# Expert job ordering in `route`: per-expert positions, job starts and the job table on VectorE and TensorE

A Trainium2 kernel in raw Bass, reviewed for correctness before it was run.

## The reference

~~~python
import math
import jax, jax.numpy as jnp
from jax import lax
import numpy as np
D_MODEL = 1024
BATCH = 1
SEQ = 1024
DEPTH = 1
N_META = 16
BLK = 128
WINDOW = 128
ROPE_THETA = 10000.0
EPS = 1e-6
NEG_INF = -1e30
SWA_HQ = 8
SWA_HKV = 2
SWA_G = SWA_HQ // SWA_HKV
SWA_DH = 64
DIFF_H = 8
DIFF_DQ = 32
DIFF_DV = 2 * DIFF_DQ
IN_WIDTHS = (SWA_HQ * SWA_DH, SWA_HKV * SWA_DH, SWA_HKV * SWA_DH,
             DIFF_H * 2 * DIFF_DQ, DIFF_H * 2 * DIFF_DQ, DIFF_H * DIFF_DV)
IN_WIDTH = 2304
MIX_WIDTH = SWA_HQ * SWA_DH + DIFF_H * DIFF_DV
N_EXPERTS = 32
TOP_K = 4
D_FF = D_MODEL
SWIGLU_LIMIT = 7.0
SWIGLU_ALPHA = 1.702
MOE_BLK = 128
kernel_name = "hymba_swa_sink_diffattn_gptoss_moe"
def _rmsnorm(x, g, eps=EPS):
    xf = x.astype(jnp.float32)
    y = xf * lax.rsqrt(jnp.mean(xf * xf, axis=-1, keepdims=True) + eps)
    return (y * g.astype(jnp.float32)).astype(x.dtype)
def _rope(x, pos):
    d = x.shape[-1]
    inv = ROPE_THETA ** (-jnp.arange(0, d, 2, dtype=jnp.float32) / d)
    ang = pos.astype(jnp.float32)[:, None] * inv[None, :]
    cos = jnp.cos(ang)[None, :, None, :]
    sin = jnp.sin(ang)[None, :, None, :]
    xf = x.astype(jnp.float32)
    x1, x2 = xf[..., : d // 2], xf[..., d // 2:]
    out = jnp.concatenate([x1 * cos - x2 * sin, x2 * cos + x1 * sin], axis=-1)
    return out.astype(x.dtype)
def _band(t):
    pad = [(0, 0)] * t.ndim
    pad[1] = (1, 1)
    tp = jnp.pad(t, pad)
    return jnp.concatenate([tp[:, :-2], tp[:, 1:-1], tp[:, 2:]], axis=2)
def _swa_sink_attention(q, k, v, sink, pos):
    B, L = q.shape[0], q.shape[1]
    P = BLK - N_META
    nb = (L + P) // BLK
    front = ((0, 0), (P, 0), (0, 0), (0, 0))
    qb = jnp.pad(q, front).reshape(B, nb, BLK, SWA_HKV, SWA_G, SWA_DH)
    kb = jnp.pad(k, front).reshape(B, nb, BLK, SWA_HKV, SWA_DH)
    vb = jnp.pad(v, front).reshape(B, nb, BLK, SWA_HKV, SWA_DH)
    k_band, v_band = _band(kb), _band(vb)
    k_meta, v_meta = k[:, :N_META], v[:, :N_META]
    pb = jnp.concatenate([jnp.full((P,), -1, jnp.int32), pos]).reshape(nb, BLK)
    pbp = jnp.pad(pb, ((1, 1), (0, 0)), constant_values=-1)
    p_band = jnp.concatenate([pbp[:-2], pbp[1:-1], pbp[2:]], axis=1)
    band_ok = (p_band[:, None, :] >= N_META) & (jnp.abs(pb[:, :, None] - p_band[:, None, :]) <= WINDOW)
    scale = SWA_DH ** -0.5
    s_meta = jnp.einsum('bnqhgd,bkhd->bnhgqk', qb, k_meta, preferred_element_type=jnp.float32) * scale
    s_band = jnp.einsum('bnqhgd,bnkhd->bnhgqk', qb, k_band, preferred_element_type=jnp.float32) * scale
    s_band = jnp.where(band_ok[None, :, None, None], s_band, NEG_INF)
    s_sink = jnp.broadcast_to(sink.astype(jnp.float32).reshape(1, 1, SWA_HKV, SWA_G, 1, 1),
                              s_meta.shape[:-1] + (1,))
    probs = jax.nn.softmax(jnp.concatenate([s_meta, s_band, s_sink], axis=-1), axis=-1).astype(v.dtype)
    o = (jnp.einsum('bnhgqk,bkhd->bnqhgd', probs[..., :N_META], v_meta)
         + jnp.einsum('bnhgqk,bnkhd->bnqhgd', probs[..., N_META:N_META + 3 * BLK], v_band))
    return o.reshape(B, nb * BLK, SWA_HQ * SWA_DH)[:, P:]
def _diff_attention(q1, q2, k1, k2, v, lam):
    B, L = q1.shape[0], q1.shape[1]
    nq = -(-L // BLK)
    pad_q = ((0, 0), (0, nq * BLK - L), (0, 0), (0, 0))
    def to_blocks(t):
        return jnp.moveaxis(jnp.pad(t, pad_q).reshape(B, nq, BLK, DIFF_H, DIFF_DQ), 1, 0)
    scale = DIFF_DQ ** -0.5
    def one_block(qs):
        a, b = qs
        p1 = jax.nn.softmax(jnp.einsum('bqhd,bkhd->bhqk', a, k1, preferred_element_type=jnp.float32) * scale, axis=-1)
        p2 = jax.nn.softmax(jnp.einsum('bqhd,bkhd->bhqk', b, k2, preferred_element_type=jnp.float32) * scale, axis=-1)
        return jnp.einsum('bhqk,bkhd->bqhd', (p1 - lam * p2).astype(v.dtype), v)
    o = lax.map(one_block, (to_blocks(q1), to_blocks(q2)))
    return jnp.moveaxis(o, 0, 1).reshape(B, nq * BLK, DIFF_H, DIFF_DV)[:, :L]
def _clamped_swiglu(a):
    glu, lin = a[..., :D_FF], a[..., D_FF:]
    glu = jnp.minimum(glu, SWIGLU_LIMIT)
    lin = jnp.clip(lin, -SWIGLU_LIMIT, SWIGLU_LIMIT)
    return glu * jax.nn.sigmoid(SWIGLU_ALPHA * glu) * (lin + 1.0)
def _moe(h, w_router, b_router, w_mlp1, b_mlp1, w_mlp2, b_mlp2):
    T, D = h.shape
    logits = (h @ w_router + b_router).astype(jnp.float32)
    top_val, top_idx = lax.top_k(logits, TOP_K)
    gates = jax.nn.softmax(top_val, axis=-1)
    A = T * TOP_K
    flat_e = top_idx.reshape(A)
    flat_tok = jnp.arange(A, dtype=jnp.int32) // TOP_K
    flat_gate = gates.reshape(A)
    order = jnp.argsort(flat_e)
    e_sorted = flat_e[order]
    counts = jnp.bincount(flat_e, length=N_EXPERTS).astype(jnp.int32)
    padded = (counts + MOE_BLK - 1) // MOE_BLK * MOE_BLK
    pad_end = jnp.cumsum(padded)
    pad_start = pad_end - padded
    start = jnp.cumsum(counts) - counts
    dest = pad_start[e_sorted] + (jnp.arange(A, dtype=jnp.int32) - start[e_sorted])
    n_blocks = -(-A // MOE_BLK) + N_EXPERTS
    n_slots = n_blocks * MOE_BLK
    slot_tok = jnp.full((n_slots,), T, jnp.int32).at[dest].set(flat_tok[order])
    slot_gate = jnp.zeros((n_slots,), jnp.float32).at[dest].set(flat_gate[order])
    block_start = jnp.arange(n_blocks, dtype=jnp.int32) * MOE_BLK
    block_expert = jnp.minimum(jnp.searchsorted(pad_end, block_start, side='right'), N_EXPERTS - 1)
    h_ext = jnp.concatenate([h, jnp.zeros((1, D), h.dtype)], axis=0)
    xs = h_ext[slot_tok].reshape(n_blocks, MOE_BLK, D)
    def expert_block(args):
        xb, e = args
        a = xb @ w_mlp1[e] + b_mlp1[e]
        return _clamped_swiglu(a) @ w_mlp2[e] + b_mlp2[e]
    ys = lax.map(expert_block, (xs, block_expert)).reshape(n_slots, D)
    ys = ys * slot_gate[:, None].astype(ys.dtype)
    return jax.ops.segment_sum(ys, slot_tok, num_segments=T + 1)[:T]
def setup_inputs(seed: int = 0) -> dict:
    key = jax.random.key(seed)
    ks = jax.random.split(key, 24)
    f32 = jnp.float32
    def nrm(k, shape, s):
        return jax.random.normal(k, shape, f32) * s
    def gain(k, shape):
        return 1.0 + 0.05 * jax.random.normal(k, shape, f32)
    return {
        "x": nrm(ks[0], (BATCH, SEQ, D_MODEL), 1.0),
        "meta_tokens": nrm(ks[1], (N_META, D_MODEL), 1.0),
        "g_attn": gain(ks[2], (DEPTH, D_MODEL)),
        "w_in": nrm(ks[3], (DEPTH, D_MODEL, IN_WIDTH), D_MODEL ** -0.5),
        "g_q_swa": gain(ks[4], (DEPTH, SWA_DH)),
        "g_k_swa": gain(ks[5], (DEPTH, SWA_DH)),
        "g_q_diff": gain(ks[6], (DEPTH, DIFF_DQ)),
        "g_k_diff": gain(ks[7], (DEPTH, DIFF_DQ)),
        "sink_swa": nrm(ks[8], (DEPTH, SWA_HQ), 0.5),
        "lambda_q1": nrm(ks[9], (DEPTH, DIFF_DQ), 0.1),
        "lambda_k1": nrm(ks[10], (DEPTH, DIFF_DQ), 0.1),
        "lambda_q2": nrm(ks[11], (DEPTH, DIFF_DQ), 0.1),
        "lambda_k2": nrm(ks[12], (DEPTH, DIFF_DQ), 0.1),
        "g_diff_head": gain(ks[13], (DEPTH, DIFF_DV)),
        "w_out": nrm(ks[14], (DEPTH, MIX_WIDTH, D_MODEL), MIX_WIDTH ** -0.5),
        "g_ffn": gain(ks[15], (DEPTH, D_MODEL)),
        "w_router": nrm(ks[16], (DEPTH, D_MODEL, N_EXPERTS), D_MODEL ** -0.5),
        "b_router": nrm(ks[17], (DEPTH, N_EXPERTS), 0.01),
        "w_mlp1": nrm(ks[18], (DEPTH, N_EXPERTS, D_MODEL, 2 * D_FF), D_MODEL ** -0.5),
        "b_mlp1": nrm(ks[19], (DEPTH, N_EXPERTS, 2 * D_FF), 0.02),
        "w_mlp2": nrm(ks[20], (DEPTH, N_EXPERTS, D_FF, D_MODEL), D_FF ** -0.5),
        "b_mlp2": nrm(ks[21], (DEPTH, N_EXPERTS, D_MODEL), 0.02),
    }
def reference(x, meta_tokens, g_attn, w_in, g_q_swa, g_k_swa, g_q_diff, g_k_diff, sink_swa,
              lambda_q1, lambda_k1, lambda_q2, lambda_k2, g_diff_head, w_out, g_ffn,
              w_router, b_router, w_mlp1, b_mlp1, w_mlp2, b_mlp2):
    B = x.shape[0]
    meta = jnp.broadcast_to(meta_tokens.astype(x.dtype)[None], (B, N_META, D_MODEL))
    h = jnp.concatenate([meta, x], axis=1)
    L = h.shape[1]
    pos = jnp.arange(L, dtype=jnp.int32)
    offs = [0]
    for w in IN_WIDTHS:
        offs.append(offs[-1] + w)
    for l in range(DEPTH):
        lambda_init = 0.8 - 0.6 * math.exp(-0.3 * l)
        u = _rmsnorm(h, g_attn[l])
        proj = u @ w_in[l]
        qa, ka, va, qd, kd, vd = [proj[..., offs[i]:offs[i + 1]] for i in range(6)]
        qa = _rope(_rmsnorm(qa.reshape(B, L, SWA_HQ, SWA_DH), g_q_swa[l]), pos)
        ka = _rope(_rmsnorm(ka.reshape(B, L, SWA_HKV, SWA_DH), g_k_swa[l]), pos)
        va = va.reshape(B, L, SWA_HKV, SWA_DH)
        out_a = _swa_sink_attention(qa, ka, va, sink_swa[l], pos)
        qd = qd.reshape(B, L, DIFF_H, 2, DIFF_DQ)
        kd = kd.reshape(B, L, DIFF_H, 2, DIFF_DQ)
        q1 = _rope(_rmsnorm(qd[..., 0, :], g_q_diff[l]), pos)
        q2 = _rope(_rmsnorm(qd[..., 1, :], g_q_diff[l]), pos)
        k1 = _rope(_rmsnorm(kd[..., 0, :], g_k_diff[l]), pos)
        k2 = _rope(_rmsnorm(kd[..., 1, :], g_k_diff[l]), pos)
        vd = vd.reshape(B, L, DIFF_H, DIFF_DV)
        lam = (jnp.exp(jnp.sum(lambda_q1[l].astype(jnp.float32) * lambda_k1[l].astype(jnp.float32)))
               - jnp.exp(jnp.sum(lambda_q2[l].astype(jnp.float32) * lambda_k2[l].astype(jnp.float32)))
               + lambda_init)
        od = _diff_attention(q1, q2, k1, k2, vd, lam)
        out_b = (_rmsnorm(od, g_diff_head[l], 1e-5) * (1.0 - lambda_init)).reshape(B, L, DIFF_H * DIFF_DV)
        mixed = jnp.concatenate([out_a, out_b], axis=-1)
        h = h + mixed @ w_out[l]
        v = _rmsnorm(h, g_ffn[l]).reshape(B * L, D_MODEL)
        y = _moe(v, w_router[l], b_router[l], w_mlp1[l], b_mlp1[l], w_mlp2[l], b_mlp2[l])
        h = h + y.reshape(B, L, D_MODEL)
    return h[:, N_META:]
_drawn_inputs = setup_inputs
def setup_inputs(seed=0):
    import zlib
    import numpy as np
    out = dict(_drawn_inputs(seed))
    spreads = {}
    factors = {'g_q_swa': 5.522,
     'g_k_swa': 3.717,
     'sink_swa': 8.0,
     'lambda_q2': 3.492,
     'b_mlp1': 5.73,
     'b_mlp2': 6.584}
    for name, (base, spread) in spreads.items():
        noise = np.random.default_rng([zlib.crc32(name.encode()), seed]).standard_normal(out[name].shape)
        drawn = base * np.exp(spread * noise) if base else spread * noise
        out[name] = __import__('jax').numpy.asarray(drawn.astype(out[name].dtype))
    for name, factor in factors.items():
        out[name] = (out[name] * factor).astype(out[name].dtype)
    return out
~~~

## The kernel before

This version passed the check below.

Parts that the change does not touch are left out, as marked.

~~~python
import math
from contextlib import ExitStack
import numpy as np
import concourse.bass as bass
from concourse import mybir
F32 = mybir.dt.float32
F32R = mybir.dt.float32r
I32 = mybir.dt.int32
U32 = mybir.dt.uint32
ALU = mybir.AluOpType
ACT = mybir.ActivationFunctionType
AX = mybir.AxisListType
P = 128
D = 1024
KC = D // P
SEQ = 1024
NT = SEQ // P
N_META = 16
KEYS = SEQ + N_META
EPS = 1e-6
EPS_HEAD = 1e-5
HQ, HKV, DH = 8, 2, 64
G = HQ // HKV
HD, DQ, DV = 8, 32, 64
LAMBDA_INIT = 0.8 - 0.6 * math.exp(0.0)
QA, KA, VA, QD, KD, VD, IN_W = 0, 512, 640, 768, 1280, 1792, 2304
R_KA, R_QD, R_KD, R_W = 512, 640, 1152, 1664
RC = R_W // P
N_EXP, TOP_K = 32, 4
LIMIT, ALPHA = 7.0, 1.702
GLU_LIMIT = LIMIT / (1.0 + math.exp(-ALPHA * LIMIT))
CAP = SEQ
JOB = 2 * P
FEW = P // 2
MAX_JOBS = N_EXP + SEQ * TOP_K // JOB - 1
NJ = 64
NEG = -1e30
# ... lines 38 to 47 left out
def project(nc, a, v_all, qk_dram):
    with ExitStack() as ctx:
        sb = lambda n, s, d=F32: ctx.enter_context(nc.sbuf_tensor(n, s, d))
        used = []
        def sem(n):
            used.append(nc.alloc_semaphore(n + "_in"))
            return used[-1]
        T = NT + 1
        RAW, RING, GW = 4, 14, 512
        LATE = 2 * KC - RING
        groups = [(VD, VD + 512, None, 0, 0), (QD, QD + 512, R_QD, DQ, 0), (KD, KD + 512, R_KD, DQ, 1),
                  (QA, QA + 512, 0, DH, 0), (KA, KA + 256, R_KA, DH, 1)]
        NG = len(groups)
        rows = [P] * NT + [N_META]
        items = [(g, t) for g in range(NG) for t in range(T) if t < NT or groups[g][0] not in (QD, QA)]
        NI = len(items)
        first_of = [items.index((g, 0)) for g in range(NG)]
        last_of = [max(i for i in range(NI) if items[i][0] == g) for g in range(NG)]
        FH = first_of[1]
        NP = NG * KC
# ... lines 68 to 92 left out
        ptu = ctx.enter_context(nc.psum_tensor("ptu", [P, 2, 512], F32))
        ptq = ctx.enter_context(nc.psum_tensor("ptq", [P, 2, 512], F32))
        pp = ctx.enter_context(nc.psum_tensor("pp", [P, 4, 512], F32))
# ... lines 96 to 254 left out
        def _(dve):
            step = chained(dve, dve_chain)
            dve.memset(eps[:, :], EPS).then_inc(consts_set, 1)
            def norm(t):
# ... lines 259 to 264 left out
                dve.scalar_tensor_tensor(out=us[0:r, :], in0=xs[0:r, t % 2, :], scalar=rs[0:r, t:t + 1],
                                         in1=g_sb[0:r, :], op0=ALU.mult, op1=ALU.mult).then_inc(u_done, 1)
            def low_w(p):
                w = groups[p // KC][1] - groups[p // KC][0]
# ... lines 269 to 271 left out
            def low_u(t):
# ... lines 273 to 275 left out
                dve.tensor_tensor(ut_lo[:, :, n], ptu[:, :, :].rearrange("p b (c n) -> p (b c) n", n=P)[:, :, 0:r],
                                  ut_hi[:, :, n].bitcast(F32), ALU.subtract).then_inc(ulo_done, 1)
            def head_sums(i):
                r, w, d = heads(i)[0:3]
                h = i - FH
                dve.wait_ge(sq_done, h + 1)
                if h >= 1:
                    dve.wait_ge(hstd_done, h)
                dve.tensor_reduce(hs[0:r, 0:w // d], split_heads(sq[0:r, 0:w], d), AX.X, ALU.add).then_inc(hs_done, 1)
            def normalise(i):
                r, w, d = heads(i)[0:3]
# ... lines 287 to 291 left out
                dve.tensor_tensor(split_heads(qn[0:r, h % 2, 0:w], d), split_heads(pr[0:r, h % 2, 0:w], d),
                                  hr[0:r, 0:nh].unsqueeze(2).broadcast_to((r, nh, d)), ALU.mult).then_inc(qn_done, 1)
            def rotate(i):
                r, w, d, _, c = heads(i)
# ... lines 296 to 306 left out
                if h >= 2:
                    dve.wait_ge(qk_ps, h - 1)
                dve.tensor_tensor(o[:, :, 0, :], x[:, :, 0, :], y[:, :, 0, :], ALU.subtract).then_inc(ro_done, 1)
                dve.tensor_tensor(o[:, :, 1, :], x[:, :, 1, :], y[:, :, 1, :], ALU.add).then_inc(ro_done, 1)
            def low_qk(i):
# ... lines 312 to 316 left out
                dve.tensor_tensor(lo[:, h % 2, 0:w // P, 0:r], ptq[:, h % 2, 0:w].rearrange("p (c n) -> p c n", n=P)[:, :, 0:r],
                                  hi[:, h % 2, 0:w // P, 0:r].bitcast(F32), ALU.subtract).then_inc(lo_done, 1)
            norm(0)
            for p in range(2):
# ... lines 321 to 325 left out
            step(dve.tensor_scalar(gains[:, 0, :], gains[:, 0, :], DH ** -0.5, None, ALU.mult))
            dve.tensor_scalar(gaind[:, 0, :], gaind[:, 0, :], DQ ** -0.5, None, ALU.mult).then_inc(consts_set, 1)
            for m in range(NI + 5):
                if FH <= m - 4 < NI:
# ... lines 330 to 345 left out
        def _(pool):
            pool.wait_ge(consts_set, 2)
            pool.wait_ge(const_landed, 16 * 8)
            def squares(i):
# ... lines 350 to 354 left out
                if items[i][0] == NG - 1:
                    pool.tensor_copy(v_all[0:r, items[i][1], 0:128], pr[0:r, h % 2, 128:256])
                pool.tensor_tensor(sq[0:r, 0:w], pr[0:r, h % 2, 0:w], pr[0:r, h % 2, 0:w], ALU.mult).then_inc(sq_done, 1)
            def gain_and_sine(i):
                r, w, d, gain, c = heads(i)
# ... lines 360 to 362 left out
                table = gains if d == DH else gaind
                pool.tensor_tensor(v, v, table[0:r, gain, :].unsqueeze(1).broadcast_to((r, nh, d)), ALU.mult).then_inc(gain_done, 1)
                pool.wait_ge(gain_done, h + 1)
                if h >= 1:
# ... lines 367 to 369 left out
                for s in range(2):
                    pool.tensor_tensor(y[:, :, s, :], q[:, :, 1 - s, :], sin, ALU.mult).then_inc(t2_done, 1)
            for m in range(FH + 1, NI + 5):
                if FH <= m - 1 < NI:
# ... lines 374 to 425 left out
C_ID, C_TRI, C_EXP, C_BASE, C_JOB, C_STEP, C_W = 0, 128, 256, 288, 320, 384, 388
class RouteWeights:
    LOADS = 8
    def __init__(self, nc, ctx):
        sb = lambda n, s, d=F32: ctx.enter_context(nc.sbuf_tensor(n, s, d, side="right"))
# ... lines 431 to 438 left out
        self.landed = ctx.enter_context(nc.semaphore("route_landed"))
    def load(self, sp, a):
        landed = self.landed
        sp.dma_start(self.cst[:, :], a["consts"][:, :]).then_inc(landed, 16)
        sp.dma_start(self.gd[:, :], a["g_diff_head"][0, :].partition_broadcast(P)).then_inc(landed, 16)
        for c in range(2):
# ... lines 445 to 448 left out
        with self.nc.allow_non_contiguous_dma("128 byte rows, once"):
            sp.dma_start(self.wr[:, :, :], a["w_router"][0].rearrange("(k p) n -> p k n", p=P)).then_inc(landed, 16)
        sp.dma_start(self.ones[:, :], a["ones"][:, :]).then_inc(landed, 16)
class DiffStacks:
    def __init__(self, nc, ctx):
        sb = lambda n, s, d=F32: ctx.enter_context(nc.sbuf_tensor(n, s, d))
        sem = lambda n: ctx.enter_context(nc.semaphore(n))
# ... lines 456 to 471 left out
def attend_diff(nc, a, v_all, mixed, qk_dram, stacks, weights):
    with ExitStack() as ctx:
        sb = lambda n, s, d=F32: ctx.enter_context(nc.sbuf_tensor(n, s, d))
        sem = lambda n: ctx.enter_context(nc.semaphore(n))
        ps = lambda n, s: ctx.enter_context(nc.psum_tensor(n, s, F32))
# ... lines 477 to 494 left out
        S = lambda i: s_ps[i][:, :, :].rearrange("p b n -> p (b n)")
# ... lines 496 to 503 left out
        U = HD * NT
        NG = U // 4
        LAG = 7
        STEPS = U + LAG + 2
# ... lines 508 to 569 left out
        def _(dve):
            step = chained(dve, dve_chain)
            dve.wait_ge(const_landed, 16 * 5)
            for i in range(2):
                dve.tensor_tensor_reduce(lam[:, 2 * i, :], lam[:, 2 * i, :], lam[:, 2 * i + 1, :], 1.0, 0.0,
                                         ALU.mult, ALU.add, lw[:, i:i + 1]).then_inc(lam_dots, 1)
            dve.memset(zero[:, :], 0.0)
            dve.wait_ge(lam_exp, 1)
# ... lines 578 to 580 left out
            def meta_scores(h):
# ... lines 582 to 585 left out
                dve.tensor_reduce(meta_nm[:, h % 2, :], x, AX.X, ALU.max, negate=True)
                dve.tensor_scalar(meta_s[:, h % 2, :, :], x, -1.0, None, ALU.mult).then_inc(x_copied, 1)
            def maximum(n, i):
                k, at = (2 * n + i) % 4, 2 * (n % NT) + i
# ... lines 590 to 595 left out
                dve.tensor_tensor_reduce(e[:, n % 2, i, 0:SEQ], S(i), zero[:, :], -1.0, meta_nm[:, (n // NT) % 2, at:at + 1],
                                         ALU.add, ALU.min, nm[:, k:k + 1]).then_inc(nm_ready, 1)
            def invert(u):
                dve.wait_ge(exp_done, 2 * u + 2)
# ... lines 600 to 602 left out
            def combine_halves(u):
# ... lines 604 to 608 left out
                dve.scalar_tensor_tensor(out=dsb[:, b, :], in0=e[:, b, 1, :], scalar=ratio[:, b:b + 1],
                                         in1=e[:, b, 0, :], op0=ALU.mult, op1=ALU.add).then_inc(combined, 1)
            def store_out(g):
                h, t0 = g // 2, 4 * (g % 2)
# ... lines 613 to 634 left out
        def _(pool):
            pool.wait_ge(lam_done, 1)
            for n in range(U + 1):
# ... lines 638 to 643 left out
                if n >= 1:
# ... lines 645 to 648 left out
                    pool.tensor_scalar(ratio[:, u % 2:u % 2 + 1], total[:, u % 16, 0:1], inverse[:, u % 16, 1:2], lw[:, 5:6],
                                       ALU.mult, ALU.mult).then_inc(ratio_done, 1)
        @block.tensor
        def _(pe):
# ... lines 653 to 663 left out
            def meta_scores(h):
                pe.wait_ge(st_sem[h % 2], 16 * 8 * (h // 2 + 1))
                free_x(("scores", h))
                for t in range(NT):
                    for i in range(2):
                        k = 2 * t + i
                        ins = pe.matmul(x_ps[:, k * N_META:(k + 1) * N_META], q_st[:, h % 2, i, t * P:(t + 1) * P],
                                        k_st[:, h % 2, i, SEQ:KEYS], start=True, stop=True)
                ins.then_inc(x_ready, 1)
            def transposes(u):
# ... lines 674 to 684 left out
            def values(m0, m1):
                for m in range(m0, m1):
# ... lines 687 to 696 left out
                    ins = pe.matmul(o_ps[DV:P, :], vt, pt[0:r, g % 2, c, :], start=(c == 0), stop=(c == 8),
                                    skip_group_check=True)
                    if c == 8:
                        ins.then_inc(o_ready, 1)
# ... lines 701 to 724 left out
def attend_window(nc, a, v_all, mixed, qk_dram, stacks):
    with ExitStack() as ctx:
        sb = lambda n, s, d=F32: ctx.enter_context(nc.sbuf_tensor(n, s, d))
        sem = lambda n: ctx.enter_context(nc.semaphore(n))
        ps = lambda n, s: ctx.enter_context(nc.psum_tensor(n, s, F32))
        BW = 3 * P + N_META
# ... lines 731 to 757 left out
        U = NT * HKV
# ... lines 759 to 856 left out
        def _(dve):
            step = chained(dve, dve_chain)
            dve.wait_ge(landed, 16 * 3)
            for n in range(U + 3):
                if n < U:
# ... lines 862 to 869 left out
                    step(dve.tensor_tensor(mx[:, b, :], mx[:, b, :], sink[:, g * G:(g + 1) * G], ALU.max))
                    dve.tensor_scalar(nm[:, b, :], mx[:, b, :], -1.0, None, ALU.mult).then_inc(nm_done, 1)
                    dve.tensor_tensor(xs[:, b, :], sink[:, g * G:(g + 1) * G], mx[:, b, :], ALU.subtract).then_inc(sink_in, 1)
                if 1 <= n <= U:
                    u = n - 1
# ... lines 875 to 880 left out
                if n >= 3:
# ... lines 882 to 885 left out
                    for j in range(G):
                        hcol = (g * G + j) * DH
                        ins = dve.tensor_scalar(mixed[:, t, hcol:hcol + DH], ob_ps[:, j * DV:(j + 1) * DV],
                                                rl[:, u % 4, j:j + 1], None, ALU.mult)
                    ins.then_inc(ob_done, 1)
        @block.scalar
# ... lines 892 to 910 left out
                        act.wait_ge(ob_ready, u - 1)
                    act.copy(ot[:, u % 2, :], o_ps[0:DV, :]).then_inc(ot_done, 1)
def route(nc, a, mixed, gates, jobs, chosen, h2_dram, v_dram, slot_dram, weights):
    with ExitStack() as ctx:
        sb = lambda n, s, d=F32: ctx.enter_context(nc.sbuf_tensor(n, s, d))
        sem = lambda n: ctx.enter_context(nc.semaphore(n))
        ps = lambda n, s: ctx.enter_context(nc.psum_tensor(n, s, F32))
        w_sb, wr, br, gd, gf = weights.w_sb, weights.wr, weights.br, weights.gd, weights.gf
        cst, ones, landed = weights.cst, weights.ones, weights.landed
        xs = sb("xs4", [P, 2, D])
        hsq = sb("hsq", [P, HD * DV])
        hs = sb("hs4", [P, HD])
        hr = sb("hr4", [P, HD])
        wo_hi = sb("w_out_hi", [P, KC, D], F32R)
        wo_lo = sb("w_out_lo", [P, KC, D], F32R)
        mt_hi = sb("mt_hi", [P, 2, KC, P], F32R)
        mt_lo = sb("mt_lo", [P, 2, KC, P], F32R)
        h2 = sb("h2", [P, 2, D])
        vs = sb("vs", [P, 2, D])
        vt = sb("vt", [P, KC, P])
        ss = sb("ss4", [P, NT])
        rs = sb("rs4", [P, NT])
        eps = sb("eps4", [P, 2])
        lg = sb("lg", [P, N_EXP])
        top = sb("top", [P, NT, 8])
        idx = sb("idx", [P, 8], U32)
        idf = sb("idf", [P, 8])
        sel = sb("sel", [P, N_EXP])
        acc = sb("acc", [P, N_EXP])
        pos = sb("pos", [P, N_EXP])
        junk = sb("junk", [P, N_EXP])
        dst = sb("dst", [P, NT, TOP_K])
        dsti = sb("dsti", [P, NT, TOP_K], U32)
        code = sb("code", [P, NT, TOP_K, 2], U32)
        none = sb("none", [P, N_EXP * CAP * 2 // P], U32)
        gsum = sb("gsum", [P, NT])
        ec = sb("ec", [N_EXP, 8])
        ej = sb("ej", [N_EXP, 3, NJ])
        jf = sb("jf", [1, 6, NJ])
        tm_ps, tv_ps = ps("tm_ps", [P, 2, 512]), ps("tv_ps", [P, 512])
        o_ps, r_ps = ps("o4_ps", [P, 4, 512]), ps("r_ps", [P, 512])
        x_sem = [sem(f"x4_landed{i}") for i in range(2)]
        h2_sem = [sem(f"h2_stored{i}") for i in range(2)]
        v_sem = [sem(f"v_stored{i}") for i in range(2)]
        cleared, scattered = sem("slots_cleared"), sem("slots_written")
        ready, ones_set, codes_set = sem("consts4_set"), sem("ones_set"), sem("codes_set")
        hs_done, hstd_done, head_done = sem("hs4_done"), sem("hstd4_done"), sem("head_done")
        wo_high, wo_low = sem("w_out_high"), sem("w_out_low")
        tm_ready, mt_high, mt_low = sem("tm_ready"), sem("mt_high"), sem("mt_low")
        o_ready, h2_done = sem("o4_ready"), sem("h2_done")
        ss_done, std_done, v_done = sem("ss4_done"), sem("std4_done"), sem("v_done")
        tv_ready, vt_done = sem("tv_ready"), sem("vt_done")
        r_ready, lg_done, sel_done, rank_ready, dst_done = (sem("r_ready"), sem("lg_done"), sem("sel_done"),
                                                            sem("rank_ready"), sem("dst_done"))
        gates_in, gates_exp = sem("gates_in"), sem("gates_exp")
        cnt_ready, jobs_step, jobs_in = sem("cnt_ready"), sem("jobs_step"), sem("jobs_in")
        dve_chain = sem("dve_chain4")
        block = ctx.enter_context(nc.Block())
        NL = RouteWeights.LOADS
        def piece(i):
            b, k = divmod(i, KC // 2)
            return slice(2 * k, 2 * k + 2), slice(512 * b, 512 * b + 512)
        turned = lambda: tm_ps[:, :, :].rearrange("p b (c n) -> p (b c) n", n=P)
        @block.sync
        def _(sp):
            def load_x(t):
                if t >= 2:
                    sp.wait_ge(h2_done, 2 * (t - 1))
                sp.dma_start(xs[:, t % 2, :], a["x"][0, t * P:(t + 1) * P, :]).then_inc(x_sem[t % 2], 16)
            load_x(0)
            load_x(1)
            for t in range(NT):
                sp.wait_ge(h2_done, 2 * (t + 1))
# ... lines 984 to 1054 left out
        def _(dve):
# ... lines 1056 to 1059 left out
            dve.wait_ge(landed, 16 * NL)
            dve.tensor_scalar(gd[:, :], gd[:, :], 1.0 - LAMBDA_INIT, None, ALU.mult).then_inc(ones_set, 1)
            dve.wait_ge(ones_set, 1)
            def heads(t):
                m = mixed[:, t, 512:1024]
                v = m.rearrange("p (h d) -> p h d", d=DV)
                step(dve.tensor_tensor(hsq[:, :], m, m, ALU.mult))
                if t >= 1:
                    dve.wait_ge(head_done, t)
                dve.tensor_reduce(hs[:, :], hsq[:, :].rearrange("p (h d) -> p h d", d=DV), AX.X, ALU.add).then_inc(hs_done, 1)
                dve.wait_ge(hstd_done, t + 1)
                step(dve.reciprocal(hr[:, :], hr[:, :]))
                step(dve.tensor_tensor(v, v, hr[:, :].unsqueeze(2).broadcast_to((P, HD, DV)), ALU.mult))
                dve.tensor_tensor(v, v, gd[:, :].unsqueeze(1).broadcast_to((P, HD, DV)), ALU.mult).then_inc(head_done, 1)
            def copy_mt(t):
                dve.wait_ge(mt_high, t + 1)
                dve.tensor_tensor(mt_lo[:, t % 2, :, :], turned(), mt_hi[:, t % 2, :, :].bitcast(F32), ALU.subtract
                                  ).then_inc(mt_low, 1)
            def low_w(i):
                k, n = piece(i)
                dve.wait_ge(wo_high, i + 1)
                dve.tensor_tensor(wo_lo[:, k, n], w_sb[:, k, n], wo_hi[:, k, n].bitcast(F32), ALU.subtract).then_inc(wo_low, 1)
            def residual(t, b):
                dve.wait_ge(x_sem[t % 2], 16 * (t // 2 + 1))
# ... lines 1084 to 1089 left out
            def normalise(t):
                dve.wait_ge(std_done, t + 1)
                step(dve.reciprocal(rs[:, t:t + 1], rs[:, t:t + 1]))
                dve.scalar_tensor_tensor(out=vs[:, t % 2, :], in0=h2[:, t % 2, :], scalar=rs[:, t:t + 1], in1=gf[:, :],
                                         op0=ALU.mult, op1=ALU.mult).then_inc(v_done, 1)
            def choose(u):
                dve.wait_ge(r_ready, u + 1)
                step(dve.tensor_tensor(lg[:, :], r_ps[:, 0:N_EXP], br[:, :], ALU.add))
                step(dve.max(top[:, u, :], lg[:, :]))
                step(dve.max_index(idx[:, :], top[:, u, :], lg[:, :]))
                step(dve.tensor_copy(idf[:, :], idx[:, :]))
                for k in range(TOP_K):
                    ins = dve.tensor_scalar(chosen[:, u, k, :], cst[:, C_EXP:C_EXP + N_EXP], idf[:, k:k + 1], None, ALU.is_equal)
                step(ins)
                dve.tensor_reduce(sel[:, :], chosen[:, u, :, :].rearrange("p k e -> p e k"), AX.X, ALU.add).then_inc(sel_done, 1)
            def place(u):
                dve.wait_ge(rank_ready, u + 1)
                step(dve.tensor_tensor(pos[:, :], r_ps[:, 32:64], cst[:, C_BASE:C_BASE + N_EXP], ALU.add))
                for k in range(TOP_K):
                    step(dve.tensor_tensor_reduce(junk[:, :], chosen[:, u, k, :], pos[:, :], 1.0, 0.0, ALU.mult, ALU.add,
                                                  dst[:, u, k:k + 1]))
                step(dve.tensor_tensor(acc[:, :], acc[:, :], sel[:, :], ALU.add))
                dve.tensor_copy(dsti[:, u, :], dst[:, u, :]).then_inc(dst_done, 1)
            heads(0)
            for i in range(4):
                low_w(i)
            copy_mt(0)
            for i in range(4, 8):
                low_w(i)
            heads(1)
            for t in range(NT + 2):
                if t < NT:
                    residual(t, 0)
                if t + 1 < NT:
                    copy_mt(t + 1)
                if t >= 2:
                    place(t - 2)
                if t + 2 < NT:
                    heads(t + 2)
                if t < NT:
                    residual(t, 1)
                    normalise(t)
                if 1 <= t <= NT:
                    choose(t - 1)
            dve.tensor_tensor(gates[:, :, :], top[:, :, 0:TOP_K], top[:, :, 0:1].broadcast_to((P, NT, TOP_K)),
                              ALU.subtract).then_inc(gates_in, 1)
            dve.wait_ge(gates_exp, 1)
            step(dve.tensor_reduce(gsum[:, :], gates[:, :, :], AX.X, ALU.add))
            step(dve.reciprocal(gsum[:, :], gsum[:, :]))
            step(dve.tensor_tensor(gates[:, :, :], gates[:, :, :], gsum[:, :].unsqueeze(2).broadcast_to((P, NT, TOP_K)), ALU.mult))
            step(dve.memset(ec[:, :], 1.0))
            dve.wait_ge(cnt_ready, 1)
            step(dve.tensor_copy(ec[:, 2:3], r_ps[0:N_EXP, 64:65]))
            step(dve.tensor_scalar(ej[:, 0, 0:4], cst[0:N_EXP, C_STEP:C_STEP + 4], ec[:, 2:3], None, ALU.is_lt))
            dve.tensor_reduce(ec[:, 1:2], ej[:, 0, 0:4], AX.X, ALU.add).then_inc(jobs_step, 1)
            dve.wait_ge(jobs_step, 1)
            dve.wait_ge(cnt_ready, 2)
            step(dve.tensor_copy(ec[:, 4:5], r_ps[0:N_EXP, 65:66]))
            step(dve.tensor_tensor(ec[:, 3:4], ec[:, 4:5], ec[:, 1:2], ALU.add))
            step(dve.tensor_scalar(ej[:, 0, :], cst[0:N_EXP, C_JOB:C_JOB + NJ], ec[:, 3:4], None, ALU.is_ge))
            step(dve.tensor_scalar(ej[:, 1, :], cst[0:N_EXP, C_JOB:C_JOB + NJ], ec[:, 4:5], None, ALU.is_ge))
            dve.tensor_tensor(ej[:, 2, :], ej[:, 1, :], ej[:, 0, :], ALU.subtract).then_inc(jobs_step, 1)
            dve.wait_ge(cnt_ready, 3)
            step(dve.tensor_copy(jf[0:1, 0:3, :], r_ps[0:1, 128:128 + 3 * NJ].rearrange("p (r n) -> p r n", n=NJ)))
            step(dve.tensor_tensor(jf[0:1, 3, :], cst[0:1, C_JOB:C_JOB + NJ], jf[0:1, 1, :], ALU.subtract))
            step(dve.scalar_tensor_tensor(out=jf[0:1, 4, :], in0=jf[0:1, 3, :], scalar=-float(JOB), in1=jf[0:1, 2, :],
                                          op0=ALU.mult, op1=ALU.add))
            step(dve.tensor_scalar(jf[0:1, 5, :], jf[0:1, 4, :], float(P), None, ALU.is_gt))
            step(dve.tensor_scalar(jf[0:1, 2, :], jf[0:1, 4, :], float(P + FEW), None, ALU.is_gt))
            step(dve.tensor_tensor(jf[0:1, 5, :], jf[0:1, 5, :], jf[0:1, 2, :], ALU.add))
            step(dve.tensor_scalar(jf[0:1, 0, :], jf[0:1, 0, :], float(N_EXP - 1), None, ALU.min))
            step(dve.tensor_scalar(jf[0:1, 3, :], jf[0:1, 3, :], 3.0, None, ALU.min))
            step(dve.tensor_scalar(jf[0:1, 3, :], jf[0:1, 3, :], float(JOB), None, ALU.mult))
            step(dve.scalar_tensor_tensor(out=jf[0:1, 4, :], in0=jf[0:1, 0, :], scalar=float(CAP), in1=jf[0:1, 3, :],
                                          op0=ALU.mult, op1=ALU.add))
            step(dve.tensor_copy(jobs[0:1, 0, :], jf[0:1, 0, :]))
            step(dve.tensor_copy(jobs[0:1, 1, :], jf[0:1, 4, :]))
            step(dve.tensor_copy(jobs[0:1, 2, :], jf[0:1, 5, :]))
            step(dve.tensor_copy(jobs[0:1, 3, 0:1], r_ps[0:1, 127:128]))
        @block.tensor
        def _(pe):
            ident = cst[:, C_ID:C_ID + P]
            pe.wait_ge(landed, 16 * NL)
            pe.wait_ge(ones_set, 1)
            def transpose_mixed(t):
                pe.wait_ge(head_done, t + 1)
                if t >= 1:
                    pe.wait_ge(mt_low, t)
                for k in range(KC):
                    ins = pe.transpose(tm_ps[:, k // 4, (k % 4) * P:(k % 4 + 1) * P], mixed[:, t, k * P:(k + 1) * P], ident)
                ins.then_inc(tm_ready, 1)
            def project_out(t, b, k0, k1):
                if b == 0:
                    pe.wait_ge(mt_low, t + 1)
                    if t >= 2:
                        pe.wait_ge(h2_done, 2 * (t - 1))
                for k in range(k0, k1):
                    if t == 0:
                        pe.wait_ge(wo_low, KC // 2 * b + k // 2 + 1)
# ... lines 1189 to 1199 left out
                    k = 4 * b + c
                    ins = pe.transpose(tv_ps[:, c * P:(c + 1) * P], vs[:, t % 2, k * P:(k + 1) * P], ident)
                ins.then_inc(tv_ready, 1)
            def logits(t):
                pe.wait_ge(vt_done, 2 * t + 2)
                if t >= 1:
                    pe.wait_ge(dst_done, t)
                for k in range(KC):
                    ins = pe.matmul(r_ps[:, 0:N_EXP], vt[:, k, :], wr[:, k, :], start=(k == 0), stop=(k == KC - 1))
                ins.then_inc(r_ready, 1)
            def ranks(t):
                pe.wait_ge(sel_done, t + 1)
                pe.matmul(r_ps[:, 32:64], ones[:, :], acc[:, :], start=True, stop=False)
                pe.matmul(r_ps[:, 32:64], cst[:, C_TRI:C_TRI + P], sel[:, :], start=False, stop=True).then_inc(rank_ready, 1)
            transpose_mixed(0)
            for t in range(NT + 2):
                if t < NT:
                    project_out(t, 0, 0, KC)
                if t + 1 < NT:
                    transpose_mixed(t + 1)
                if t >= 2:
                    ranks(t - 2)
                if 1 <= t <= NT:
                    transpose_v(t - 1, 0)
                if t < NT:
                    project_out(t, 1, 0, KC // 2)
                if 1 <= t <= NT:
                    transpose_v(t - 1, 1)
                if t < NT:
                    project_out(t, 1, KC // 2, KC)
                if 1 <= t <= NT:
                    logits(t - 1)
            pe.wait_ge(dst_done, NT)
            pe.matmul(r_ps[0:N_EXP, 64:65], acc[:, :], ones[:, 0:1], start=True, stop=True).then_inc(cnt_ready, 1)
            pe.wait_ge(jobs_step, 1)
            pe.matmul(r_ps[0:1, 127:128], ec[:, 1:2], ones[0:N_EXP, 0:1], start=True, stop=True)
            pe.matmul(r_ps[0:N_EXP, 65:66], cst[0:N_EXP, C_TRI:C_TRI + N_EXP], ec[:, 1:2], start=True, stop=True
                      ).then_inc(cnt_ready, 1)
            pe.wait_ge(jobs_step, 2)
            pe.matmul(r_ps[0:1, 128:128 + NJ], ones[0:N_EXP, 0:1], ej[:, 0, :], start=True, stop=True)
            pe.matmul(r_ps[0:1, 128 + NJ:128 + 2 * NJ], ec[:, 1:2], ej[:, 0, :], start=True, stop=True)
            pe.matmul(r_ps[0:1, 128 + 2 * NJ:128 + 3 * NJ], ec[:, 2:3], ej[:, 2, :], start=True, stop=True).then_inc(cnt_ready, 1)
def experts(nc, a, jobs, v_dram, slot_dram, y_dram):
    with ExitStack() as ctx:
        sb = lambda n, s, d=F32: ctx.enter_context(nc.sbuf_tensor(n, s, d))
        sem = lambda n: ctx.enter_context(nc.semaphore(n))
        ps = lambda n, s: ctx.enter_context(nc.psum_tensor(n, s, F32))
        NP = 12
        RAW, SPL, AHEAD = 6, 4, 3
        PK = KC // 2
        raw = sb("raw", [P, RAW, PK * 512])
        whi = sb("whi", [P, SPL, PK * 512], F32R)
        wlo = sb("wlo", [P, SPL, PK * 512], F32R)
        xg = sb("xg", [P, 2, D])
        xt_hi = sb("xt_hi", [P, 2, KC, P], F32R)
        xt_lo = sb("xt_lo", [P, 2, KC, P], F32R)
        ht_hi = sb("ht_hi", [P, 2, KC, P], F32R)
        ht_lo = sb("ht_lo", [P, 2, KC, P], F32R)
        sg = sb("sg", [P, 2, 512])
        lin = sb("lin", [P, 2, 512])
        low = sb("low_rows", [FEW, 512])
        gf = sb("g_few", [FEW, 512])
        hh = sb("hh", [P, 2, 512])
        ys = sb("ys", [P, 2, D])
        b1 = sb("b1", [P, 2 * D])
        idn = sb("idn", [P, 2, 2], U32)
        idm = sb("idm", [P, 2], U32)
        idc = sb("idc", [P, 2], U32)
        ident = sb("ident5", [P, P])
        gl_ps = ps("gl_ps", [P, 2, 2, 512])
        y_ps = ps("y_ps", [P, 2, 512])
        t_ps = ps("t5_ps", [P, 2, 512])
        G, LIN = 0, 1
        w_landed = [sem(f"w_landed{i}") for i in range(RAW)]
        const_landed, setup = sem("const_landed5"), sem("setup5")
        hi_done, lo_done, w_used = sem("hi_split"), sem("lo_split"), sem("w_used")
        b1_landed, b1_used = sem("b1_landed"), sem("b1_used")
# ... lines 1277 to 1291 left out
        L = bass.ds
# ... lines 1293 to 1307 left out
        DONE = (1, 3, 5, 7, 11)
# ... lines 1309 to 1314 left out
        def _(sp):
# ... lines 1316 to 1330 left out
            load(1, e0)
            sp.dma_start(ident[:, :], a["consts"][:, C_ID:C_ID + P]).then_inc(const_landed, 16)
            for k in range(2, RAW):
                load(k, e0)
# ... lines 1335 to 1498 left out
        def _(dve):
# ... lines 1500 to 1508 left out
            def split(j, k):
                dve.wait_ge(hi_done, j * NP + (k + 1))
                dve.tensor_tensor(wlo[:, k % SPL, :], raw[:, k % RAW, :], whi[:, k % SPL, :].bitcast(F32), ALU.subtract
                                  ).then_inc(lo_done, 1)
            def hidden(j, c, half, rows):
                dve.wait_ge(g_out[half], j * 2 + (c + 2))
                dve.wait_ge(t_ready[half], j * 2 + (c + 1))
                dve.scalar_tensor_tensor(out=hh[0:rows, half, :], in0=sg[0:rows, half, :], scalar=GLU_LIMIT,
                                         in1=lin[0:rows, half, :], op0=ALU.min, op1=ALU.mult).then_inc(h_ready[half], 1)
            def clamp(j, c, half, rows):
                dve.wait_ge(l_in[half], j * 2 + (c + 2))
                dve.tensor_scalar(lin[0:rows, half, :], lin[0:rows, half, :], LIMIT + 1.0, 1.0 - LIMIT, ALU.min, ALU.max
                                  ).then_inc(l_out[half], 1)
                dve.wait_ge(l_out[half], j * 2 + (c + 2))
# ... lines 1523 to 1549 left out
            def keep_h(j, c, half, kind):
                dve.wait_ge(t_hi[half], j * 2 + (c + half + 1))
                src = cols4(t_ps[:, half, :])
                if half and kind == "few":
                    dve.tensor_tensor(ht_hi[:, 1, 4 * c:4 * c + 4, FEW:P], src[:, :, 0:FEW],
                                      ht_hi[:, 1, 4 * c:4 * c + 4, 0:FEW].bitcast(F32), ALU.subtract).then_inc(t_lo[1], 1)
                else:
                    dve.tensor_tensor(ht_lo[:, half, 4 * c:4 * c + 4, :], src,
                                      ht_hi[:, half, 4 * c:4 * c + 4, :].bitcast(F32), ALU.subtract).then_inc(t_lo[half], 1)
            def keep_x0(j):
                dve.wait_ge(x0_hi, j + 1)
                dve.tensor_tensor(xt_lo[:, 0, :, :], t_ps[:, :, :].rearrange("p b (k m) -> p (b k) m", m=P),
                                  xt_hi[:, 0, :, :].bitcast(F32), ALU.subtract).then_inc(x0_lo, 1)
            def keep_x1(j, kind):
                dve.wait_ge(x1_hi, j + 2)
                if kind == "few":
                    dve.tensor_tensor(xt_hi[:, 1, :, FEW:P], t_ps[:, 1, :].rearrange("p (k m) -> p k m", m=FEW),
                                      xt_hi[:, 1, :, 0:FEW].bitcast(F32), ALU.subtract).then_inc(x1_lo, 1)
                else:
                    dve.tensor_tensor(xt_lo[:, 1, :, :], t_ps[:, :, :].rearrange("p b (k m) -> p (b k) m", m=P),
                                      xt_hi[:, 1, :, :].bitcast(F32), ALU.subtract).then_inc(x1_lo, 1)
            def few_finish(j):
                for q in range(2):
# ... lines 1573 to 1736 left out
def combine(nc, a, gates, chosen, h2_dram, y_dram, out):
    with ExitStack() as ctx:
        sb = lambda n, s, d=F32: ctx.enter_context(nc.sbuf_tensor(n, s, d))
        sem = lambda n: ctx.enter_context(nc.semaphore(n))
# ... lines 1741 to 1746 left out
        gt_ps = ctx.enter_context(nc.psum_tensor("gt_ps", [N_EXP, 2, 512], F32))
        b_ps = ctx.enter_context(nc.psum_tensor("b_ps", [P, 3, 2, 512], F32))
        pieces = [(t, 0, D) for t in range(NT - 1)] + [(NT - 1, 0, D // 2), (NT - 1, D // 2, D)]
        NQ = len(pieces)
# ... lines 1751 to 1765 left out
        def _(act):
            act.dma_start(b2[:, :], a["b_mlp2"][0]).then_inc(small_in, 16)
            act.dma_start(ident[:, :], a["consts"][:, C_ID:C_ID + P]).then_inc(small_in, 16)
            act.wait_ge(gt_ready, 1)
            act.copy(gt[:, :], gt_ps[:, :, :].rearrange("e b n -> e (b n)")).then_inc(gt_copied, 1)
# ... lines 1771 to 1791 left out
        def _(dve):
            for k in range(TOP_K):
                g = gates[:, :, k:k + 1].broadcast_to((P, NT, N_EXP))
                if k == 0:
                    dve.tensor_tensor(dense[:, :, :], chosen[:, :, 0, :], g, ALU.mult).then_inc(dense_done, 1)
                else:
                    dve.tensor_tensor(chosen[:, :, k, :], chosen[:, :, k, :], g, ALU.mult).then_inc(scaled, 1)
                    dve.wait_ge(scaled, k)
                    dve.wait_ge(dense_done, k)
                    dve.tensor_tensor(dense[:, :, :], dense[:, :, :], chosen[:, :, k, :], ALU.add).then_inc(dense_done, 1)
            for i, (t, n0, n1) in enumerate(pieces):
# ... lines 1803 to 1806 left out
                for k in range(TOP_K):
# ... lines 1808 to 1811 left out
                    dve.scalar_tensor_tensor(out=h2[:, t, n0:n1], in0=yk[:, t, k, n0:n1], scalar=gates[:, t, k:k + 1],
                                             in1=h2[:, t, n0:n1], op0=ALU.mult, op1=ALU.add).then_inc(added, 1)
def build(nc, a, out):
    dram = lambda n, s, d=F32: nc.dram_tensor(n, s, d, kind="Internal").ap()
# ... lines 1816 to 1819 left out
    with nc.sbuf_tensor("gates", [P, NT, TOP_K], F32) as gates, nc.sbuf_tensor("jobs", [1, 4, NJ], I32) as jobs, \
            ExitStack() as whole:
        with ExitStack() as late:
            with ExitStack() as early:
                v_all = early.enter_context(nc.sbuf_tensor("v_all", [P, NT + 1, 640], F32))
                project(nc, a, v_all, qk_dram)
                chosen = whole.enter_context(nc.sbuf_tensor("chosen", [P, NT, TOP_K, N_EXP], F32, side="right"))
                mixed = late.enter_context(nc.sbuf_tensor("mixed", [P, NT, D], F32, side="right"))
# ... lines 1828 to 1860 left out
_INS = ["x", "meta_tokens", "g_attn", "w_in", "g_q_swa", "g_k_swa", "g_q_diff", "g_k_diff", "sink_swa",
        "lambda_q1", "lambda_k1", "lambda_q2", "lambda_k2", "g_diff_head", "w_out", "g_ffn",
        "w_router", "b_router", "w_mlp1", "b_mlp1", "w_mlp2", "b_mlp2"]
def kernel(**inputs):
# ... lines 1865 to 1870 left out
    aps = {n[3:]: nc.dram_tensor(n, v.shape, mybir.dt.from_np(v.dtype), kind="ExternalInput").ap()
           for n, v in arrays.items()}
    out = nc.dram_tensor("out_h", (1, SEQ, D), F32, kind="ExternalOutput").ap()
# ... lines 1874 to 1877 left out
~~~

## The change

The change stops running expert jobs in plain expert order and alternates experts with more than 128 tokens with lighter ones, so that heavy and light jobs interleave. Each expert gets a position from its rank among the big or the small experts. A 32 by 32 comparison matrix (`after`) then sums the job counts of all experts placed earlier to give each expert's first job. The job table is read out by multiplying the expert index, start and count with the one-hot membership `ej[:, 2, :]`.

~~~diff
--- before.py
+++ after.py
@@ -943,9 +943,10 @@
         dsti = sb("dsti", [P, NT, TOP_K], U32)
         code = sb("code", [P, NT, TOP_K, 2], U32)
         none = sb("none", [P, N_EXP * CAP * 2 // P], U32)
         gsum = sb("gsum", [P, NT])
-        ec = sb("ec", [N_EXP, 8])
+        ec = sb("ec", [N_EXP, 16])
+        after = sb("after", [N_EXP, 2, N_EXP])
         ej = sb("ej", [N_EXP, 3, NJ])
         jf = sb("jf", [1, 6, NJ])
         tm_ps, tv_ps = ps("tm_ps", [P, 2, 512]), ps("tv_ps", [P, 512])
         o_ps, r_ps = ps("o4_ps", [P, 4, 512]), ps("r_ps", [P, 512])
@@ -1137,20 +1138,33 @@
             step(dve.tensor_reduce(gsum[:, :], gates[:, :, :], AX.X, ALU.add))
             step(dve.reciprocal(gsum[:, :], gsum[:, :]))
             step(dve.tensor_tensor(gates[:, :, :], gates[:, :, :], gsum[:, :].unsqueeze(2).broadcast_to((P, NT, TOP_K)), ALU.mult))
             step(dve.memset(ec[:, :], 1.0))
+            step(dve.tensor_reduce(ec[:, 0:1], cst[0:N_EXP, C_TRI + P - N_EXP:C_TRI + P], AX.X, ALU.add))
             dve.wait_ge(cnt_ready, 1)
             step(dve.tensor_copy(ec[:, 2:3], r_ps[0:N_EXP, 64:65]))
             step(dve.tensor_scalar(ej[:, 0, 0:4], cst[0:N_EXP, C_STEP:C_STEP + 4], ec[:, 2:3], None, ALU.is_lt))
-            dve.tensor_reduce(ec[:, 1:2], ej[:, 0, 0:4], AX.X, ALU.add).then_inc(jobs_step, 1)
-            dve.wait_ge(jobs_step, 1)
+            step(dve.tensor_reduce(ec[:, 1:2], ej[:, 0, 0:4], AX.X, ALU.add))
+            dve.tensor_scalar(ec[:, 5:6], ec[:, 2:3], float(P), None, ALU.is_gt).then_inc(jobs_step, 1)
             dve.wait_ge(cnt_ready, 2)
+            step(dve.tensor_copy(ec[:, 6:8], r_ps[0:N_EXP, 66:68]))
+            step(dve.tensor_scalar(ec[:, 8:9], ec[:, 7:8], -1.0, float(N_EXP), ALU.mult, ALU.add))
+            step(dve.tensor_scalar(ec[:, 9:10], ec[:, 6:7], ec[:, 8:9], ec[:, 6:7], ALU.min, ALU.add))
+            step(dve.tensor_tensor(ec[:, 10:11], ec[:, 0:1], ec[:, 6:7], ALU.subtract))
+            step(dve.tensor_scalar(ec[:, 11:12], ec[:, 10:11], 1.0, ec[:, 7:8], ALU.add, ALU.min))
+            step(dve.tensor_tensor(ec[:, 11:12], ec[:, 11:12], ec[:, 10:11], ALU.add))
+            step(dve.tensor_tensor(ec[:, 9:10], ec[:, 9:10], ec[:, 11:12], ALU.subtract))
+            step(dve.tensor_scalar(ec[:, 12:13], ec[:, 9:10], ec[:, 5:6], ec[:, 11:12], ALU.mult, ALU.add))
+            dve.tensor_scalar(after[:, 0, :], cst[0:N_EXP, C_ID:C_ID + N_EXP], ec[:, 12:13], None, ALU.mult).then_inc(jobs_step, 1)
+            dve.wait_ge(cnt_ready, 3)
+            dve.tensor_scalar(after[:, 1, :], r_ps[0:N_EXP, 68:68 + N_EXP], ec[:, 12:13], None, ALU.is_gt).then_inc(jobs_step, 1)
+            dve.wait_ge(cnt_ready, 4)
             step(dve.tensor_copy(ec[:, 4:5], r_ps[0:N_EXP, 65:66]))
             step(dve.tensor_tensor(ec[:, 3:4], ec[:, 4:5], ec[:, 1:2], ALU.add))
             step(dve.tensor_scalar(ej[:, 0, :], cst[0:N_EXP, C_JOB:C_JOB + NJ], ec[:, 3:4], None, ALU.is_ge))
             step(dve.tensor_scalar(ej[:, 1, :], cst[0:N_EXP, C_JOB:C_JOB + NJ], ec[:, 4:5], None, ALU.is_ge))
             dve.tensor_tensor(ej[:, 2, :], ej[:, 1, :], ej[:, 0, :], ALU.subtract).then_inc(jobs_step, 1)
-            dve.wait_ge(cnt_ready, 3)
+            dve.wait_ge(cnt_ready, 5)
             step(dve.tensor_copy(jf[0:1, 0:3, :], r_ps[0:1, 128:128 + 3 * NJ].rearrange("p (r n) -> p r n", n=NJ)))
             step(dve.tensor_tensor(jf[0:1, 3, :], cst[0:1, C_JOB:C_JOB + NJ], jf[0:1, 1, :], ALU.subtract))
             step(dve.scalar_tensor_tensor(out=jf[0:1, 4, :], in0=jf[0:1, 3, :], scalar=-float(JOB), in1=jf[0:1, 2, :],
                                           op0=ALU.mult, op1=ALU.add))
@@ -1232,13 +1246,18 @@
             pe.wait_ge(dst_done, NT)
             pe.matmul(r_ps[0:N_EXP, 64:65], acc[:, :], ones[:, 0:1], start=True, stop=True).then_inc(cnt_ready, 1)
             pe.wait_ge(jobs_step, 1)
             pe.matmul(r_ps[0:1, 127:128], ec[:, 1:2], ones[0:N_EXP, 0:1], start=True, stop=True)
-            pe.matmul(r_ps[0:N_EXP, 65:66], cst[0:N_EXP, C_TRI:C_TRI + N_EXP], ec[:, 1:2], start=True, stop=True
+            pe.matmul(r_ps[0:N_EXP, 66:67], cst[0:N_EXP, C_TRI:C_TRI + N_EXP], ec[:, 5:6], start=True, stop=True)
+            pe.matmul(r_ps[0:N_EXP, 67:68], ones[0:N_EXP, 0:N_EXP], ec[:, 5:6], start=True, stop=True).then_inc(cnt_ready, 1)
+            pe.wait_ge(jobs_step, 2)
+            pe.matmul(r_ps[0:N_EXP, 68:68 + N_EXP], ones[0:N_EXP, 0:N_EXP], after[:, 0, :], start=True, stop=True
                       ).then_inc(cnt_ready, 1)
-            pe.wait_ge(jobs_step, 2)
-            pe.matmul(r_ps[0:1, 128:128 + NJ], ones[0:N_EXP, 0:1], ej[:, 0, :], start=True, stop=True)
-            pe.matmul(r_ps[0:1, 128 + NJ:128 + 2 * NJ], ec[:, 1:2], ej[:, 0, :], start=True, stop=True)
+            pe.wait_ge(jobs_step, 3)
+            pe.matmul(r_ps[0:N_EXP, 65:66], after[:, 1, :], ec[:, 1:2], start=True, stop=True).then_inc(cnt_ready, 1)
+            pe.wait_ge(jobs_step, 4)
+            pe.matmul(r_ps[0:1, 128:128 + NJ], ec[:, 0:1], ej[:, 2, :], start=True, stop=True)
+            pe.matmul(r_ps[0:1, 128 + NJ:128 + 2 * NJ], ec[:, 4:5], ej[:, 2, :], start=True, stop=True)
             pe.matmul(r_ps[0:1, 128 + 2 * NJ:128 + 3 * NJ], ec[:, 2:3], ej[:, 2, :], start=True, stop=True).then_inc(cnt_ready, 1)
 def experts(nc, a, jobs, v_dram, slot_dram, y_dram):
     with ExitStack() as ctx:
         sb = lambda n, s, d=F32: ctx.enter_context(nc.sbuf_tensor(n, s, d))
~~~

## The check

The check is the build for the chip, then a run in the instruction-level simulator with its race detector on. The run must end, and the outputs must be finite and agree with the reference within bounds. The ways it can end:

A. it passes
B. a data race: two accesses to the same memory (SBUF, PSUM or DRAM) that nothing orders, a PSUM bank conflict among them
C. a semaphore race: a wait that different increments can meet, or an increment or clear that is not ordered with a wait and can change what the wait sees
D. deadlock or hang: instructions wait on each other for ever, whether the build finds the cycle, the simulator stops, or the run times out
E. NaN or inf turns up in an output or on the way
F. wrong values: finite, but they differ from the reference by more than the check allows
G. a read of memory that was never written or still holds another tile's data, or an access out of bounds
H. the build refuses the kernel: no space, an operand or instruction that the hardware rules do not allow, or a check of the builder such as low-precision accumulation
I. the chip stops the program with an error

## The review, before the run

**Expert index, `ec[:, 0:1]` (least trusted).** Everything new needs this column to hold e on partition e. It is the rank source in `ec[:, 0:1], ec[:, 6:7], ALU.subtract`. It is also the weight in `pe.matmul(r_ps[0:1, 128:128 + NJ], ec[:, 0:1], ej[:, 2, :], ...)`. It is filled by reducing `cst[0:N_EXP, C_TRI + P - N_EXP:C_TRI + P]`, which is rows 0..31 and columns 96..127 of the triangle.

The contents of the triangle follow from its uses:
- A matmul computes lhsT.T @ rhs (the Trainium skill, "TensorE: Matmul & The Clock Gate").
- `ranks` needs tri[k, m] = 1 exactly when k precedes m.
- The old prefix `cst[0:N_EXP, C_TRI:C_TRI + N_EXP]` had to give starts in forward expert order, because the old row 0 counted finished experts.
- `b2` is loaded in natural order and is used with `chosen`, so expert columns are not reversed.

The triangle is therefore strictly upper. Every column 96..127 lies above every row 0..31, so each sum is 32. No ordering consistent with the old kernel rescues it, since row counts cannot rise with e under a forward order.

**Consequences, with B big experts.** For typical counts near 128, B is about 15 and each expert has one job.
- `ec10` is 32 − bb, where bb is the number of big experts before e. It should be the number of small experts before e.
- Small experts get position B + 32 − bb, so neighbours with the same bb tie.
- `is_gt` gives tied experts the same start, so their membership overlaps in `ej[:, 2, :]`.
- Row 0 becomes 32 times the number of members, and `float(N_EXP - 1), None, ALU.min` clamps it to 31. Every real job loads expert 31's weights. Big experts' jobs, which do not tie, use slots from 31·1024.
- A tie of n experts at start s makes `jf3` equal to s − n·s. The slot base moves back by (n−1)·s·256, and goes negative only when (n−1)·s exceeds 124.
- Job indices left without a member read expert 0 at slot 768, which is normally empty.

Most (token, k) rows of `y_dram` are then never produced. In the passing version each row was written by its own expert's job, so nothing visible needs an initial fill. `combine` reads those rows through `yk` and multiplies them into `h2`. Unwritten memory is NaN in the simulator, so NaN in the sum is the likeliest first symptom. If `y_dram` is zeroed in unseen code, the result is plainly wrong values instead. A negative slot base would be an out-of-bounds read.

**Semaphores.** `jobs_step` is raised four times: ec5, after0, after1 and ej2. PE waits for 1, 2, 3 and 4. `cnt_ready` is raised five times and DVE waits for 1 to 5. The handshake strictly alternates, so there is no deadlock. Dropping `dve.wait_ge(jobs_step, 1)` is safe: `cnt_ready` 2 comes from PE after its own wait on `jobs_step` 1. `place` already relies on that transitive pattern for `sel`.

**PSUM bank `r_ps`.** The columns are disjoint: 64, 65, 66, 67, 68..99, 127 and 128..319. Each DVE read follows the matching `cnt_ready`, and PE writes again only after the next `jobs_step`. Every group is start and stop in one matmul. Clearing the bits leaves neighbouring data intact (the Trainium skill, "PSUM — Partial Sum Buffer"), so column 127 survives to the end.

**DVE chain.** Each dependent `ec` write goes through `step`, except that of `ec[:, 5:6]`, which DVE reads only behind `cnt_ready` 2. `after[:, 0, :]` and `after[:, 1, :]` are read only by PE, behind `jobs_step`.

**Shapes and space.** All new operands are 32 partitions from 0 and fp32. Two pointer scalars share a dtype. `after` adds 256 bytes per partition and `ec` 32, which is small.

**Comparison matrix.** after0 is diag(position), the ones matmul broadcasts it, and after1[k, m] is pos[m] > pos[k]. The start formula would be right for distinct positions. With a true index, the interleave formulas also give a permutation.

**Beyond the last job.** Membership is zero, so row 0 is 0 and the kind is 0. This is harmless for prefetch.

Chances: A 2%, B 3%, C 1%, D 2%, E 50%, F 28%, G 11%, H 2%, I 1%.

Forecast: E.

## The result

The version produced NaN or inf.

~~~text
NonfiniteError: y_dram has 476160 nan elements, 90.8203125%
~~~

## The repair

A later version passed the same check. Against the failing version:

~~~diff
--- before.py
+++ after.py
@@ -1133,19 +1133,20 @@
                 if 1 <= t <= NT:
                     choose(t - 1)
             dve.tensor_tensor(gates[:, :, :], top[:, :, 0:TOP_K], top[:, :, 0:1].broadcast_to((P, NT, TOP_K)),
                               ALU.subtract).then_inc(gates_in, 1)
             dve.wait_ge(gates_exp, 1)
             step(dve.tensor_reduce(gsum[:, :], gates[:, :, :], AX.X, ALU.add))
             step(dve.reciprocal(gsum[:, :], gsum[:, :]))
             step(dve.tensor_tensor(gates[:, :, :], gates[:, :, :], gsum[:, :].unsqueeze(2).broadcast_to((P, NT, TOP_K)), ALU.mult))
             step(dve.memset(ec[:, :], 1.0))
-            step(dve.tensor_reduce(ec[:, 0:1], cst[0:N_EXP, C_TRI + P - N_EXP:C_TRI + P], AX.X, ALU.add))
+            step(dve.tensor_reduce(ec[:, 0:1], cst[0:N_EXP, C_TRI:C_TRI + P], AX.X, ALU.add))
+            step(dve.tensor_scalar(ec[:, 0:1], ec[:, 0:1], -1.0, float(P - 1), ALU.mult, ALU.add))
             dve.wait_ge(cnt_ready, 1)
             step(dve.tensor_copy(ec[:, 2:3], r_ps[0:N_EXP, 64:65]))
             step(dve.tensor_scalar(ej[:, 0, 0:4], cst[0:N_EXP, C_STEP:C_STEP + 4], ec[:, 2:3], None, ALU.is_lt))
             step(dve.tensor_reduce(ec[:, 1:2], ej[:, 0, 0:4], AX.X, ALU.add))
             dve.tensor_scalar(ec[:, 5:6], ec[:, 2:3], float(P), None, ALU.is_gt).then_inc(jobs_step, 1)
             dve.wait_ge(cnt_ready, 2)
             step(dve.tensor_copy(ec[:, 6:8], r_ps[0:N_EXP, 66:68]))
             step(dve.tensor_scalar(ec[:, 8:9], ec[:, 7:8], -1.0, float(N_EXP), ALU.mult, ALU.add))
             step(dve.tensor_scalar(ec[:, 9:10], ec[:, 6:7], ec[:, 8:9], ec[:, 6:7], ALU.min, ALU.add))
~~~

## Why

**The fault.** One line fills the expert index:

`step(dve.tensor_reduce(ec[:, 0:1], cst[0:N_EXP, C_TRI + P - N_EXP:C_TRI + P], AX.X, ALU.add))`

It sums rows 0..31 of the triangle over its columns 96..127. The triangle has a 1 at [k, m] when k < m. Every column index in that slice is larger than every row index, so all 32 entries of each row are 1. `ec[:, 0:1]` is therefore 32 on every partition, where the later code needs e on partition e.

**First use, the positions.** `ec[:, 0:1], ec[:, 6:7], ALU.subtract` should give the number of small experts before e. It gives 32 minus the number of big experts before e. Two small experts with no big one between them get the same position. `ALU.is_gt` then gives both the same start in `ec[:, 4:5]`, and their rows overlap in `ej[:, 2, :]`.

**Second use, the job table.** `pe.matmul(r_ps[0:1, 128:128 + NJ], ec[:, 0:1], ej[:, 2, :], ...)` returns 32 for a job with one member and 32n for n members. `float(N_EXP - 1), None, ALU.min` clamps both to 31.
- An untied expert's first job has offset 0, so its slot base is 31·1024. It repeats expert 31's first window.
- A tied job at start s > 0 has offset s − n·s, which is negative. Its base falls back into other experts' slots, still under expert number 31.
- The n−1 job indices after a tie of n one-job experts have no member. From index 3 on they read expert 0 from slot 768.

The number of jobs, a sum of `ec[:, 1:2]`, does not depend on the index and stays correct. Most of those jobs simply never visit their own expert's slots, so most rows of `y_dram` are never written.

**The message.** 476160 / 0.908203125 is 524288, which is 128·4·1024 = P·TOP_K·D. That is the size of one token tile's expert rows, which fits one load of `yk`. 476160 is exactly 465·1024, so the count fits 465 whole rows of 512 being NaN and 47 finite. Never-written memory is NaN in the simulator, and whole missing rows are what the wrong job table produces.

**The repair.** Two lines matter, and the diff holds nothing else. The first reduces the full row, `cst[0:N_EXP, C_TRI:C_TRI + P]`, which for a strictly upper triangle sums to 127 − e. The second,

`step(dve.tensor_scalar(ec[:, 0:1], ec[:, 0:1], -1.0, float(P - 1), ALU.mult, ALU.add))`

turns that into 127 − (127 − e) = e. Both uses then get the true index. Positions are distinct, experts that have jobs get distinct starts, and each job names its own expert and slots.

This is a cure: nothing clears `y_dram` or relaxes the check, and the output also agrees with the reference. The pass also confirms the triangle, since one that included the diagonal would give e − 1.

**Not settled.** The message names neither the instruction nor the tile, and the line that loads `yk` is left out. The count of 47 finite rows is not derived here, because it depends on the drawn token counts per expert. How many finite rows held wrong values is not shown either.

## On a chip

Yes: the job table is wrong arithmetic, so a chip would also run most jobs on the wrong slots, under expert number 31 or, where an index has no member, expert 0, and `combine` would add whatever bytes `y_dram` already held for the missing rows. The output would be wrong with nothing in the shown code to report it. This rests on the code; no chip run is shown.

## The review in hindsight

The review found the fault and forecast the right letter. The deciding step was to work out the triangle from its other uses, the rank matmul and the old prefix matmul. It then placed the slice against the diagonal: "Every column 96..127 lies above every row 0..31, so each sum is 32." The repair's 127 − row sum bears out the strictly upper triangle.

It carried the value 32 through both uses, to the clamp at 31, the ties and the unvisited slots, and arrived at missing rows of `y_dram`. A NaN count of exactly 465 row widths matches that. It held back 28% for wrong values in case `y_dram` was zeroed in left-out code, and the run shows that these rows were not. The negative slot base it allowed for did not show up as an earlier stop. Its closed suspicions on semaphores, the PSUM bank and the comparison matrix hold up, since the repair leaves all of that code as it was.

## What to carry to other kernels

When a constant table is reused to derive something new, evaluate the slice for two or three concrete rows. A block of a 0/1 triangular mask that does not straddle the diagonal is constant and carries no index. When an index column drives which work items run, follow a wrong value through to the buffer that the jobs fill. Rows of a float DRAM buffer that no job visits stay unwritten and appear in the simulator as NaN in whole-row multiples, so a reported count that divides exactly by the row width points to missing rows rather than scattered bad arithmetic.
